# A change to a kernel

A Trainium2 kernel in raw Bass. Each change is traced through the code before it is run; then its result is given, and at the end why.

## The inputs

From the reference program:

~~~python
D_MODEL = 2048
BATCH = 1
SEQ = 512
DEPTH = 1
CHUNK = 64
Q_BLOCK = 128
D_MIX = D_MODEL
FOX_WIDTH = D_MIX // 2
GLA_WIDTH = D_MIX - FOX_WIDTH
FOX_HEAD_DIM = 128
FOX_HEADS = FOX_WIDTH // FOX_HEAD_DIM
GLA_HEADS = 4
GLA_DV = GLA_WIDTH // GLA_HEADS
GLA_DK = GLA_DV // 2
GLA_KEY_WIDTH = GLA_HEADS * GLA_DK
GLA_GATE_RANK = 16
GLA_GATE_TEMP = 16.0
D_FF = 4 * D_MODEL
N_MOD = 6
EPS = 1e-6
IN_SIZES = (FOX_WIDTH, FOX_WIDTH, FOX_WIDTH, FOX_HEADS,
            GLA_KEY_WIDTH, GLA_KEY_WIDTH, GLA_WIDTH, GLA_GATE_RANK, GLA_WIDTH)
IN_OFFSETS = tuple(int(o) for o in np.cumsum(IN_SIZES)[:-1])
D_IN_PROJ = int(sum(IN_SIZES))
kernel_name = "hymba_fox_gla_sandwich_adaln_block"
_drawn_inputs = setup_inputs
def setup_inputs(seed: int = 0) -> dict:
    key = jax.random.key(seed)
    ks = jax.random.split(key, 20)
    nrm = lambda k, shape, s: jax.random.normal(k, shape, jnp.float32) * s
    gain = lambda k, shape: 1.0 + nrm(k, shape, 0.02)
    L = DEPTH
    return {
        "x": nrm(ks[0], (BATCH, SEQ, D_MODEL), 1.0),
        "c": nrm(ks[1], (BATCH, D_MODEL), 1.0),
        "w_ada": nrm(ks[2], (L, D_MODEL, N_MOD * D_MODEL), 0.5 * D_MODEL ** -0.5),
        "b_ada": nrm(ks[3], (L, N_MOD * D_MODEL), 0.02),
        "g_pre_mix": gain(ks[4], (L, D_MODEL)),
        "g_post_mix": gain(ks[5], (L, D_MODEL)),
        "w_in": nrm(ks[6], (L, D_MODEL, D_IN_PROJ), D_MODEL ** -0.5),
        "b_fgate": 2.0 + nrm(ks[7], (L, FOX_HEADS), 0.1),
        "w_gla_a2": nrm(ks[8], (L, GLA_GATE_RANK, GLA_KEY_WIDTH), GLA_GATE_RANK ** -0.5),
        "b_gla_a2": nrm(ks[9], (L, GLA_KEY_WIDTH), 0.02),
        "g_fox_out": gain(ks[10], (L, FOX_HEADS, FOX_HEAD_DIM)),
        "g_gla_out": gain(ks[11], (L, GLA_HEADS, GLA_DV)),
        "w_out": nrm(ks[12], (L, D_MIX, D_MODEL), D_MIX ** -0.5),
        "g_pre_mlp": gain(ks[13], (L, D_MODEL)),
        "g_post_mlp": gain(ks[14], (L, D_MODEL)),
        "w_mlp_in": nrm(ks[15], (L, D_MODEL, D_FF), D_MODEL ** -0.5),
        "w_mlp_out": nrm(ks[16], (L, D_FF, D_MODEL), D_FF ** -0.5),
    }
def setup_inputs(seed=0):
    import zlib
    import numpy as np
    out = dict(_drawn_inputs(seed))
    spreads = {}
    factors = {'g_pre_mix': 6.624,
     'g_post_mix': 21.421,
     'b_fgate': 6.149,
     'b_gla_a2': 8.0,
     'g_fox_out': 200.0,
     'g_gla_out': 70.855,
     'g_pre_mlp': 84.828,
     'g_post_mlp': 106.097}
    for name, (base, spread) in spreads.items():
        noise = np.random.default_rng([zlib.crc32(name.encode()), seed]).standard_normal(out[name].shape)
        drawn = base * np.exp(spread * noise) if base else spread * noise
        out[name] = __import__('jax').numpy.asarray(drawn.astype(out[name].dtype))
    for name, factor in factors.items():
        out[name] = (out[name] * factor).astype(out[name].dtype)
    return out
~~~

## The kernel

This version passes the check below. Parts that the changes do not touch are left out, as marked.

~~~python
from contextlib import ExitStack
import numpy as np
import concourse.bass as bass
from concourse import mybir
F32 = mybir.dt.float32
F32R = mybir.dt.float32r
ALU = mybir.AluOpType
ACT = mybir.ActivationFunctionType
AX_X = mybir.AxisListType.X
P = 128
KIB = 1024
def build_block(nc, x, c, w_ada, b_ada, g_pre_mix, g_post_mix, w_in, b_fgate, w_gla_a2, b_gla_a2,
                g_fox_out, g_gla_out, w_out, g_pre_mlp, g_post_mlp, w_mlp_in, w_mlp_out, out):
    _, SEQ, D = x.shape
    KT = D // P
    TB = SEQ // P
    FOX_HEADS, FOX_DIM = g_fox_out.shape[1:]
    GLA_HEADS, GLA_DV = g_gla_out.shape[1:]
    RANK, GLA_KEYS = w_gla_a2.shape[1:]
# ... lines 20 to 35 left out
    TILES = 6
    FOX_GROUPS = FOX_HEADS // 2
    GROUPS = FOX_GROUPS + GLA_HEADS
    QA, QB, KA, KB, VA, VB = range(6)
    GK, GV0, GV1, GR0, GR1, GQ = range(6)
    GLA_TILES = TILES - 1
# ... lines 42 to 53 left out
    SHIFT_M, SCALE_M, GATE_M, SHIFT_F, SCALE_F, GATE_F = [n * D for n in range(6)]
    Q_GF = 1
    S_BLOCKS = KT // 4
    M_BLOCKS = 2 * S_BLOCKS
# ... lines 58 to 60 left out
    G_USED = F_USED + FOX_GROUPS * F_ITEMS
    F_IN = 32 * M_BLOCKS
    G_IN = F_IN + 32 * FOX_GROUPS * F_ITEMS // 2
    F_COL = M_BLOCKS
    G_COL = F_COL + FOX_GROUPS
# ... lines 66 to 72 left out
    with ExitStack() as ctx:
        base = 16512
        R_A = base
        R_B = R_A + 64 * KIB
        R_C = R_B + 32 * KIB
        R_G = R_C + 48 * KIB
        R_T = R_G + 12 * KIB
# ... lines 80 to 89 left out
        xn_t = at("xn_t", [P, KT, SEQ], R_B)
# ... lines 91 to 105 left out
        grp = at("grp", [P, TILES, SEQ], R_G)
        y = at("y", [P, TB, D], R_G)
        am_item = [at(f"am_item{s}", [P, 4, 512], (R_AD, R_AD + 8 * KIB, R_G, R_G + 8 * KIB)[s]) for s in range(4)]
        am_acc = [at(f"am_acc{s}", [P, 512], (R_T + 12 * KIB, R_T + 14 * KIB, R_C + 6 * KIB)[s]) for s in range(3)]
# ... lines 110 to 164 left out
        ones = small("ones", [P, P])
# ... lines 166 to 173 left out
        a2h = small("a2h", [RANK, P])
# ... lines 175 to 187 left out
        pair = [ctx.enter_context(nc.psum_tensor(f"pair{b}", [P, 2, 512], F32)) for b in range(4)]
        bank = [pair[b // 2][:, b % 2, :] for b in range(8)]
        BA, BB = bank[6], bank[7]
# ... lines 191 to 204 left out
        a2_in = sem("a2_in")
# ... lines 206 to 211 left out
        fill_in = [sem(f"fill_in{b}") for b in range(S_BLOCKS)]
# ... lines 213 to 224 left out
        ev_act = sem("ev_act")
# ... lines 226 to 234 left out
        x_tr = sem("x_tr")
        xt_act = sem("xt_act")
# ... lines 237 to 241 left out
        am_used = sem("am_used")
        am_sum = sem("am_sum")
        am_col = sem("am_col")
# ... lines 245 to 264 left out
        gla_z = sem("gla_z")
# ... lines 266 to 382 left out
        def out_psum(cg):
            return pair[(X, W)[cg // 2]][:, cg % 2, :]
        def quarters(dc):
            return y_t1[:, :, dc, :], y_t1[:, :, 2 + dc, :], y_t2[:, :, dc, :], y_t2[:, :, 2 + dc, :]
        PIECES = [(slice(h * HALF, (h + 1) * HALF), k) for h in range(2) for k in range(KT // 2)]
        PIECES += [(slice(0, SEQ), k) for k in range(KT // 2, KT)]
        N_PIECES, SECOND, N_SECOND = len(PIECES), KT // 2, KT
        def items_used(n):
            return AM_BLOCK * (n // 4) + 4 * (n % 4)
        SPLIT_UNITS = (1, 3, 5, 7)
        def gates_read(block):
            return 3 * block + 1
        def fill_read(u):
            return gates_read(u // 2) + 1 + u % 2 if u < MM_G - 1 else FILL_TILE + GLA_HEADS - 1
        FILL_TILE = gates_read(S_BLOCKS - 1) + 2
        def halves_of(i, part):
            return 3 * i + part + 1
        def tile_count(r, b):
            return r * (TILES - 1) + b + 1
        def gla_tile_count(r, b):
            return r * (GLA_TILES - 1) + (FOX_GROUPS + b + 1)
        def group_view(t):
            return t[:, 0:2 * TILES * P].rearrange("p (k n) -> p k n", k=2)
# ... lines 406 to 411 left out
        block = ctx.enter_context(nc.Block())
        @block.sync
        def _(sp):
# ... lines 415 to 417 left out
            def load_fox(r, mm, wait=True):
                if wait:
                    slot_free(r * MM_G + mm)
                dst = group_view(w_raw[mm % 2])
                for k in range(2):
                    src = w_in_t[:, 2 * mm + k, 0:3 * FOX_WIDTH].rearrange("p (s n) -> p s n", s=3)
                    to = dst[:, k, :].rearrange("p (s n) -> p s n", s=3)
                    for part in (slice(0, 2), slice(2, 3)):
                        sp.dma_start(to[:, part, :], src[:, part, bass.ds(r * 2 * P, 2 * P)])\
                            .then_inc(w_in_s[mm % 2], 16)
            def load_gla(h, mm):
                slot_free((FOX_GROUPS + h) * MM_G + mm)
                dst = group_view(w_raw[mm % 2])
                k = slice(2 * mm, 2 * mm + 2)
                for t, col, step, width in ((GK, GK_COL, GLA_DK, GLA_DK), (GV0, GV_COL, GLA_DV, GLA_DV)):
                    sp.dma_start(dst[:, :, t * P:t * P + width],
                                 w_in_t[:, k, bass.ds(h * step + col, width)]).then_inc(w_in_s[mm % 2], 16)
                for j in range(2):
                    sp.dma_start(dst[:, j, GR0 * P:GR0 * P + GLA_DV],
                                 w_in_t[:, 2 * mm + j, bass.ds(h * GLA_DV + GR_COL, GLA_DV)]).then_inc(w_in_s[mm % 2], 16)
# ... lines 438 to 440 left out
            def load_gq(f):
                sp.wait_ge(am_used, f * F_ITEMS + F_USED)
                for j in range(4):
                    src = w_in_t[:, bass.ds(f * 4 + j, 1), GQ_COL:GQ_COL + GLA_KEYS].rearrange("p o n -> p (o n)")
# ... lines 445 to 459 left out
            def load_m2(u, role):
                dst = v_raw[raw_at[u][role]]
                f_half, d_half = ((0, 0), (1, 0), (1, 1), (0, 1))[role]
                col = d_half * (D // 2) + unit_at[u][1] * 512
                for h, block in enumerate(blocks_of(unit_at[u][0])):
                    sp.dma_start(dst[:, h, :].rearrange("p (m n) -> p m n", m=2),
                                 w_m2_t[:, block, f_half, :, col:col + 512])\
# ... lines 467 to 476 left out
            def load_ada(summed, col_a, col_b):
                for u, col in enumerate((col_a, col_b)):
                    sp.wait_ge(ada_acc[u], summed)
                    sp.dma_start(ada0[u][:, :, :], w_ada_t[:, :, bass.ds(col, P)]).then_inc(ada_in[u], 16)
            def load_f(f, i):
                sp.wait_ge(am_used, f * F_ITEMS + (F_USED + i - 1))
                for part, col in enumerate((SCALE_F, SHIFT_F)):
                    sp.dma_start(af_item[i % 2][:, :, part, :],
                                 w_ada_t[:, 2 * i:2 * i + 2, bass.ds(f * 512 + col, 512)]).then_inc(am_in[i % 2], 16)
            def load_g(h, i):
                sp.wait_ge(am_used, h * G_ITEMS + (G_USED + i - 1))
                for part in range(2):
                    k = 4 * i + 2 * part
                    sp.dma_start(ag_item[i % 2][:, 2 * part:2 * part + 2, :],
                                 w_ada_t[:, k:k + 2, bass.ds(h * 512 + GATE_M, 512)]).then_inc(am_in[i % 2], 16)
            def load_g_rows(h, dst):
                for n, (row, col) in enumerate(((b_ada, GATE_M), (g_post_mix, 0))):
                    sp.dma_start(dst[:, n, :], row[0:1, bass.ds(h * 512 + col, 512)].to_broadcast([P, 512]))\
                        .then_inc(bg_in, 16)
            def load_gate(q, k, col, g_post):
                load_ada(q, k * 2 * P + col, k * 2 * P + col + P)
                sp.wait_ge(ada_col, q)
                sp.dma_start(bg_bc[:, 0, :], b_ada[0:1, bass.ds(k * 2 * P + col, 2 * P)].to_broadcast([P, 2 * P]))\
                    .then_inc(bg_in, 16)
                sp.dma_start(bg_bc[:, 1, :], g_post[0:1, bass.ds(k * 2 * P, 2 * P)].to_broadcast([P, 2 * P]))\
                    .then_inc(bg_in, 16)
            def load_am(n):
                if n >= 4:
                    sp.wait_ge(am_used, items_used(n - 3))
                block, i = divmod(n, 4)
                col = (SCALE_M, SHIFT_M)[block // S_BLOCKS] + block % S_BLOCKS * 512
                for half in range(2):
                    k = 4 * i + 2 * half
                    sp.dma_start(am_item[n % 4][:, 2 * half:2 * half + 2, :], w_ada_t[:, k:k + 2, col:col + 512])\
# ... lines 511 to 520 left out
            sp.dma_start(rows_c[:, :], c[0:1, :].rearrange("o (k p) -> (o k) p", p=P)).then_inc(c_in, 16)
            for t in range(TB):
                load_x(t)
            for block in range(S_BLOCKS):
                for n in range(4 * block, 4 * block + 4):
                    load_am(n)
                load_wm(block)
                for u in (2 * block, 2 * block + 1):
                    load_fill(u)
            load_fox(0, 0, wait=False)
            sp.dma_start(b_fg[32:40, :], b_fgate.rearrange("o h -> h o")).then_inc(bfg_in, 16)
            FOX_AFTER = {17: (1,), 23: (2,), 25: (3,), 28: (4,), 30: (5, 6), 31: (7,)}
            for n in range(16, 32):
                load_am(n)
                for mm in FOX_AFTER.get(n, ()):
                    load_fox(0, mm, wait=mm > 1)
            def load_cumb(f):
                sp.wait_ge(ev_act, 3 * f + 1)
                for n in range(2):
                    sp.dma_start(cumb[n][:, :], cum_dram[bass.ds(2 * f + n, 1), :].to_broadcast([P, SEQ]))\
                        .then_inc(cumb_in, 16)
            F_AT = {0: (0,), 1: (1,), 2: (2, 3), 4: (4,), 5: (5,), 6: (6,), 7: (7,)}
            G_AT = {0: 0, 1: 1, 4: 2, 5: 3}
            with sp.Fori(1, FOX_GROUPS) as r:
                for mm in range(MM_G):
                    load_fox(r, mm)
                    if mm == 1:
                        sp.wait_ge(cum_out, 16)
                        load_cumb(r - 1)
                    for i in F_AT.get(mm, ()):
                        load_f(r - 1, i)
                    if mm == 1:
                        load_gq(r - 1)
            for mm in range(MM_G):
                load_gla(0, mm)
                if mm == 0:
                    load_cumb(FOX_GROUPS - 1)
                for i in F_AT.get(mm, ()):
                    load_f(FOX_GROUPS - 1, i)
                if mm == 1:
                    load_gq(FOX_GROUPS - 1)
            with sp.Fori(0, GLA_HEADS - 1) as h:
                for mm in range(MM_G):
                    load_gla(h + 1, mm)
                    if mm == 0:
                        sp.wait_ge(ev_act, 3 * (FOX_GROUPS + h) + 1)
                        sp.dma_start(a2h[:, :], w_gla_a2[0, :, bass.ds(h * P, P)]).then_inc(a2_in, 16)
                    if mm in G_AT:
                        load_g(h, G_AT[mm])
                    if mm == 3:
                        sp.wait_ge(am_col, h + G_COL)
                        load_g_rows(h, ag_bc)
            sp.wait_ge(gla_z, GLA_HEADS - 1)
            sp.dma_start(a2h[:, :], w_gla_a2[0, :, (GLA_HEADS - 1) * P:GLA_HEADS * P]).then_inc(a2_in, 16)
            for cg in range(CG):
                for mm in range(MM_O):
                    load_out(cg, mm)
                    if cg < 2 and mm == 3:
                        for i in range(2 * cg, 2 * cg + 2):
                            load_g(GLA_HEADS - 1, i)
                    if cg == 0 and mm == 1:
                        sp.wait_ge(cat_hi, 4)
                        sp.wait_ge(cat_lo, 4)
                        load_g_rows(GLA_HEADS - 1, ag_bc_last)
                if cg == 2:
                    sp.wait_ge(am_col, G_COL + GLA_HEADS)
# ... lines 587 to 660 left out
        def _(pe):
# ... lines 662 to 665 left out
            def group_steps(r, first, slot, tiles):
                for k in range(KT):
# ... lines 668 to 675 left out
                    for b in range(tiles):
                        if k == 0 and first and b < GLA_HEADS:
                            pe.wait_ge(fill_park, b + 1)
                        elif k == 0 and not first:
                            pe.wait_ge((ev_act, ev_dve)[b % 2], r * 3 - 2 + b // 2)
                        cols = slice(b * P, b * P + P)
                        last = split_mm(bank[b][:, :], (hi[:, cols], lo[:, cols]),
# ... lines 683 to 691 left out
            def f_columns(f, gates=False):
                if gates:
                    pe.wait_ge(gq_used, KT)
                    for h in range(GLA_HEADS):
                        pe.matmul(BA[:, 8 + h:9 + h], gq_acc[:, h * P:h * P + P], ones[:, 0:1], start=True, stop=True)
                pe.wait_ge(am_used, f * F_ITEMS + (F_USED + F_ITEMS))
                for part in range(2):
                    for j in range(4):
                        last = pe.matmul(BA[:, 4 * part + j:4 * part + j + 1], af_acc[:, part, j * P:j * P + P],
                                         ones[:, 0:1], start=True, stop=True)
                last.then_inc(am_sum, 1)
            def g_rows(h, dst):
                pe.wait_ge(am_used, h * G_ITEMS + (G_USED + G_ITEMS))
                pe.matmul(dst[:, :], ones[:, :], gg[:, bass.ds(h * 512, 512)], start=True, stop=True).then_inc(am_sum, 1)
            def ada_rows(q, dst):
                pe.wait_ge(ada_acc[0], q + 1)
                pe.wait_ge(ada_acc[1], q + 1)
                pe.matmul(dst[:, 0:2 * P], ones[:, :], acc[:, :], start=True, stop=True).then_inc(ada_sum, 1)
            def fox_value(f, half):
                if half == 0:
                    pe.wait_ge(ev_act, 3 * f + 3)
                    pe.wait_ge(ev_dve, 3 * f + 3)
                else:
                    pe.wait_ge(am_col, f + F_COL)
                for t in range(TB):
                    last = pe.transpose((BB, BA)[half][:, t * P:t * P + P], grp[:, VA + half, t * P:t * P + P], ident[:, :])
                last.then_inc(fox_v_tr, 1)
            def fox_logit(f, j):
# ... lines 720 to 725 left out
                pe.matmul(BA[:, 0:(i + 1) * P], grp[:, q_tile, i * P:i * P + P], grp[:, k_tile, 0:(i + 1) * P],
# ... lines 727 to 758 left out
            def gla_slot(s, h, last_head=False):
                if s == 0:
                    pe.wait_ge(ev_act, 3 * (h + FOX_GROUPS) + 3)
                    pe.wait_ge(ev_dve, 3 * (h + FOX_GROUPS) + 3)
                    pe.wait_ge(a2_in, 16 * (h + 1))
                    pe.wait_ge(fox_out, 9 * FOX_GROUPS)
                    pe.wait_ge(fox_max, 8 * FOX_GROUPS)
                    pe.wait_ge(am_col, h + G_COL)
                    pe.matmul(BA[:, :], a2h[:, :], ga_t[:, :], start=True, stop=True).then_inc(gla_z, 1)
# ... lines 768 to 773 left out
                if s == 8:
                    pe.wait_ge(gla_kd, h + 1)
                    for t in range(TB):
                        last = pe.transpose(BA[:, t * P:t * P + P], g_e[:, t * P:t * P + P], ident[:, :])
                    last.then_inc(gla_k_tr, 1)
                if s in (10, 13):
# ... lines 780 to 783 left out
                    for n in range(4):
                        t, rows = (n + 4 * (s == 13)) // 2, slice(CHUNK * (n % 2), CHUNK * (n % 2) + CHUNK)
                        last = pe.matmul((BA, BB)[n % 2][:, (n // 2) * GLA_DV:(n // 2 + 1) * GLA_DV],
                                         kd_tok[rows, t, :], gv_tok[rows, t, :], start=True, stop=True)
                    last.then_inc(gla_u, 1)
                if s in (16, 17):
                    if s == 16:
                        pe.wait_ge(gla_state, 2 * h + 2)
                    for n in range(4):
                        ch = n + 4 * (s == 17)
                        rows = slice(CHUNK * (n % 2), CHUNK * (n % 2) + CHUNK)
                        last = pe.matmul((BA, BB)[s - 16][rows, (n // 2) * GLA_DV:(n // 2 + 1) * GLA_DV],
# ... lines 796 to 798 left out
                if s in (23, 24):
# ... lines 800 to 802 left out
                    for t in range(TB):
                        last = pe.transpose((BA, BB)[half][:, t * P:t * P + P],
                                            g_o[:, t, half * P:half * P + P], ident[:, :])
                    last.then_inc(gla_o_tr, 1)
                if s == 28 and not last_head:
                    pe.wait_ge(gla_cat, 2 * h + 1)
                    g_rows(h, BA)
            pe.wait_ge(consts, 1)
            pe.wait_ge(c_in, 16)
            pe.transpose(BB[:, 0:KT], rows_c[:, :], ident[0:KT, 0:KT]).then_inc(c_steps, 1)
            pe.wait_ge(rows_in, 16 * 9)
            pe.transpose(bank[5][:, 0:6 * KT], rows_a[:, :], ident[0:6 * KT, 0:6 * KT])
            pe.transpose(bank[5][:, 128:148], rows_b[:, :], ident[0:20, 0:20]).then_inc(rows_steps, 1)
            for k in range(KT):
                if k == 0:
                    pe.wait_ge(xn_ready, TB)
                    pe.wait_ge(rows_steps, COLS_READY)
                if k >= TILES:
                    pe.wait_ge(xt_act, k - TILES + 1)
                for t in range(TB):
                    last = pe.transpose(bank[k % TILES][:, t * P:t * P + P], x_raw[:, t, k * P:k * P + P], ident[:, :])
                last.then_inc(x_tr, 1)
            def sum_columns(block):
                pe.wait_ge(am_used, items_used(4 * block + 4))
                if block:
                    pe.wait_ge(am_col, block)
                for j in range(4):
                    col = block // S_BLOCKS * 4 + j
                    last = pe.matmul(BA[:, col:col + 1], am_acc[block % 3][:, j * P:j * P + P], ones[:, 0:1],
                                     start=True, stop=True)
                last.then_inc(am_sum, 1)
            sum_columns(0)
            pe.wait_ge(xt_act, KT)
            FILL_SUMS = {3: 1, 7: 2, 11: 3, 14: S_BLOCKS}
            def fill_unit(u):
                split = u in SPLIT_UNITS
                if split:
                    i = SPLIT_UNITS.index(u)
                    pe.wait_ge(fill_w_lo, i + 1)
                for k in (2 * u, 2 * u + 1):
                    if k in FILL_SUMS:
                        sum_columns(FILL_SUMS[k])
                    if split:
                        pe.wait_ge(fill_x_lo, 2 * i + k % 2 + 1)
                    for h in range(GLA_HEADS):
                        if split:
                            last = split_mm(bank[h][:, :], (fill_hi[i % 2][:, k % 2, h, :], fill_lo[u][:, k % 2, h, :]),
                                            (in_hi[:, k, :], in_lo[:, k, :]), k == 0, k == KT - 1)
                        else:
                            last = pe.matmul(bank[h][:, :], fill_w[u][:, k % 2, h, :], in_tmp[:, k, :],
                                             start=(k == 0), stop=(k == KT - 1))
                        if k == KT - 1:
                            last.then_inc(fill_used, 1)
                if u < MM_G - 1:
                    last.then_inc(fill_used, 1)
            for block in range(S_BLOCKS):
                pe.wait_ge(fill_in[block], 64)
                for k in range(4 * block, 4 * block + 4):
                    pe.wait_ge(fill_tmp, k + 1)
                    last = pe.matmul(BB[0:40, :], wm_raw[:, k, :], in_tmp[:, k, :], start=(k == 0), stop=(k == KT - 1))
                last.then_inc(fill_used, 1)
                fill_unit(2 * block)
                fill_unit(2 * block + 1)
            FOX_SUMS = {6: S_BLOCKS + 1, 14: S_BLOCKS + 2, 22: S_BLOCKS + 3}
            def start_slot(s):
                if s in FOX_SUMS:
                    sum_columns(FOX_SUMS[s])
                if s == 30:
                    pe.wait_ge(g_ready, 1)
                    pe.matmul(BA[0:40, 8:9], g_sum[:, :], ones[:, 0:1], start=True, stop=True).then_inc(misc_sum, 1)
            group_steps(0, True, start_slot, TILES)
# ... lines 874 to 880 left out
            def first_fox_slot(s):
                if s == 0:
                    pe.wait_ge(fz_steps, CUM_READY)
                    for t in range(TB):
                        last = pe.transpose(BA[:, t * FOX_HEADS:(t + 1) * FOX_HEADS],
# ... lines 886 to 891 left out
            group_steps(1, False, first_fox_slot, TILES)
            with pe.Fori(2, FOX_GROUPS) as r:
                group_steps(r, False, fox_slots(r - 1), TILES)
            group_steps(FOX_GROUPS, False, fox_slots(FOX_GROUPS - 1, gates=True), GLA_TILES)
            with pe.Fori(0, GLA_HEADS - 1) as h:
                group_steps(h + (FOX_GROUPS + 1), False, lambda s: gla_slot(s, h), GLA_TILES)
            def x1_transpose(n):
# ... lines 899 to 907 left out
                for t in range(cols.start // P, cols.stop // P):
                    last = pe.transpose(bank[4 + n % 4][:, t * P:t * P + P], y[:, t, k * P:k * P + P], ident[:, :])
                last.then_inc(x_tr, 1)
            TRANSPOSES_AT = {0: (2,), 1: (3,), 2: (4, 5), 3: (6,), 4: (7,), 6: (8,), 7: (9, 10)}
            TRANSPOSES_AT.update({n - 3: (n,) for n in range(11, N_PIECES)})
            def out_steps(cg):
# ... lines 914 to 918 left out
                for k, t in steps:
# ... lines 920 to 926 left out
                    if k == 0:
                        if cg == 0:
                            pe.wait_ge((ev_act, ev_dve)[t % 2], GROUPS * 3 - 2 + t // 2)
                        elif cg == 1:
                            pe.wait_ge(ev_act, GROUPS * 3)
# ... lines 932 to 934 left out
                        else:
                            pe.wait_ge(y_mul, (cg - 2) * TB + t + 1)
                            if cg == 2 and t == TB - 1:
                                pe.wait_ge(am_col, G_COL + GLA_HEADS)
# ... lines 939 to 941 left out
                    last = split_mm(bank[4 * (cg % 2) + t][:, :], (in_hi[:, k, cols], in_lo[:, k, cols]), (hi, lo),
# ... lines 943 to 947 left out
                    if cg == 1 and k == KT - 2 and t == 0:
                        pe.wait_ge(y_mul, TB)
                        g_rows(GLA_HEADS - 1, bank[3])
# ... lines 951 to 954 left out
            def first_mlp_in():
                for n, (cols, k) in enumerate(PIECES):
# ... lines 957 to 962 left out
                    for t in range(4):
                        last = split_mm(bank[t][:, cols], (hi[:, t * P:t * P + P], lo[:, t * P:t * P + P]),
# ... lines 965 to 972 left out
            def mlp_in(b):
# ... lines 974 to 976 left out
                for k, t in steps:
# ... lines 978 to 989 left out
                    last = split_mm(bank[4 * (b % 2) + t][:, :], (hi[:, t * P:t * P + P], lo[:, t * P:t * P + P]),
# ... lines 991 to 995 left out
                    if b % 2 and k == KT - 2 and t == 0 and b < LAST or b == LAST and k == KT - 5 and t == 0:
                        pe.wait_ge(h_relu, 4 * b)
                        ada_rows(Q_GF + b // 2, bank[3])
# ... lines 999 to 1053 left out
        def _(act):
# ... lines 1055 to 1061 left out
            def evict_fox(r):
                for b in range(0, TILES, 2):
                    act.wait_ge(tile_sum, tile_count(r, b))
                    act.activation(grp[:, b, :], bank[b][:, :], ACT.Copy,
                                   scale=FOX_DIM ** -0.5 if b == QA else 1.0).then_inc(ev_act, 1)
            def evict_gla(r):
                for b in range(0, GLA_TILES, 2):
# ... lines 1069 to 1072 left out
                    act.activation(grp[:, b, :], bank[b][:, :], ACT.Copy).then_inc(ev_act, 1)
# ... lines 1074 to 1089 left out
            def fox_slot(s, f):
                if s == 1:
# ... lines 1092 to 1095 left out
                    act.activation(fv_tok[:, 1, :, :], BA[:, :].rearrange("p (t d) -> p t d", t=TB), ACT.Copy)\
# ... lines 1097 to 1117 left out
            def fox_bias(f, j):
# ... lines 1119 to 1121 left out
                act.activation(bias[:, 0:(i + 1) * P], cumb[j // TB][:, 0:(i + 1) * P], ACT.Identity,
                               scale=-1.0, bias=cumq[:, i, bass.ds(head, 1)]).then_inc(fox_bias_ready, 1)
            def gla_slot(s, h):
# ... lines 1125 to 1141 left out
                if s == 9:
                    act.wait_ge(gla_k_tr, h + 1)
                    act.activation(kd_tok[:, :, :], BA[:, :].rearrange("p (t d) -> p t d", t=TB), ACT.Copy)\
                        .then_inc(gla_k_tok, 1)
                if s in (17, 18):
                    n = s - 17
                    act.wait_ge(gla_o, 2 * h + n + 1)
                    act.activation(g_o[:, 2 * n:2 * n + 2, :],
                                   (BA, BB)[n][:, :].rearrange("p (t d) -> p t d", t=2), ACT.Copy,
# ... lines 1151 to 1164 left out
                act.wait_ge(x_rstd, t + 1)
                act.activation(x_raw[:, t, :], x_raw[:, t, :], ACT.Copy, scale=rstd[:, t:t + 1]).then_inc(xn_ready, 1)
            for t in range(TB):
                act.wait_ge(x_in[t], 16)
                if t:
                    act.drain()
                act.activation(x_junk[:, :], x_raw[:, t, :], ACT.Square, accum_out=ss[:, t:t + 1]).then_inc(x_ss, 1)
            for t in range(TB // 2, TB):
                scale_x(t)
            for k in range(KT):
                act.wait_ge(x_tr, k + 1)
                act.activation(xn_t[:, k, :], bank[k % TILES][:, :], ACT.Copy).then_inc(xt_act, 1)
            def fill_operand(k):
                act.wait_ge(am_col, k // 4 + 1)
                act.activation(in_tmp[:, k, :], xn_t[:, k, :], ACT.Copy, scale=mod_a[:, k:k + 1]).then_inc(fill_tmp, 1)
            def first_hi(m):
                act.wait_ge(w_in_s[m], arrived_group(0, m))
                act.wait_ge(fill_used, fill_read(4 * m + 1))
                act.activation(group_view(w_hi[m]), group_view(w_raw[m]), ACT.Copy).then_inc(hi_done, 1)
            def modulate(k):
                act.wait_ge(am_col, S_BLOCKS + k // 4 + 1)
                act.wait_ge(fill_used, fill_read(k // 2))
                act.activation(in_tmp[:, k, :], xn_t[:, k, :], ACT.Identity, scale=mod_a[:, k:k + 1],
# ... lines 1188 to 1190 left out
            def park(h):
                act.wait_ge(fill_used, FILL_TILE + h)
                act.activation(gg[:, h * 512:h * 512 + 512], bank[h][:, :], ACT.Copy).then_inc(fill_park, 1)
            def fill_w_hi(u):
                i = SPLIT_UNITS.index(u)
                act.wait_ge(fill_in[u // 2], 64)
                if i > 1:
                    act.wait_ge(fill_used, fill_read(SPLIT_UNITS[i - 2]))
                act.activation(fill_hi[i % 2][:, :, :, :], fill_w[u][:, :, :, :], ACT.Copy).then_inc(fill_halves, 1)
            def fill_x_hi(k):
                act.wait_ge(fill_tmp, k + 1)
                act.activation(in_hi[:, k, :], in_tmp[:, k, :], ACT.Copy).then_inc(fill_halves, 1)
            for block in range(S_BLOCKS):
                units = [u for u in SPLIT_UNITS if u // 2 == block]
                fill_w_hi(units[0])
                for k in range(4 * block, 4 * block + 4):
                    fill_operand(k)
                for u in units:
                    if u != units[0]:
                        fill_w_hi(u)
                    fill_x_hi(2 * u)
                    fill_x_hi(2 * u + 1)
            first_hi(0)
            first_hi(1)
            modulate(0)
            park(0)
            modulate(1)
# ... lines 1218 to 1232 left out
            act.activation(cumq[:, :, :], BA[:, 0:TB * FOX_HEADS].rearrange("p (t h) -> p t h", t=TB), ACT.Copy)\
                .then_inc(fz_steps, 1)
            act.wait_ge(fz_steps, CUMQ_READY)
            def cat_half(k):
                if k < 12:
                    act.wait_ge(w_used, (GROUPS - 1) * MM_G + k // 2 + 1)
                    if k == 0:
                        act.wait_ge(fox_out, 9 * FOX_GROUPS)
# ... lines 1241 to 1251 left out
            with act.Fori(1, FOX_GROUPS) as r:
# ... lines 1253 to 1255 left out
            group(FOX_GROUPS, lambda s: fox_slot(s, FOX_GROUPS - 1), gla_view)
            fox_tiles_free(FOX_GROUPS - 1)
            evict_gla(FOX_GROUPS)
            def gla_group(h, last=False):
                group(h + (FOX_GROUPS + 1), lambda s: gla_slot(s, h), gla_view, last)
# ... lines 1261 to 1263 left out
                evict_gla(h + (FOX_GROUPS + 1))
# ... lines 1265 to 1279 left out
            def square_y(cg, t):
# ... lines 1281 to 1284 left out
                act.activation(y[:, t, cg * 512:cg * 512 + 512], bank[4 * (cg % 2) + t][:, :], ACT.Square,
# ... lines 1286 to 1302 left out
            def modulate_first(n):
                cols, k = PIECES[n]
                act.wait_ge(x_tr, KT + n + 1)
                act.activation(in_tmp[:, k, cols], bank[4 + n % 4][:, cols], ACT.Identity, scale=mod_a[:, k:k + 1],
# ... lines 1307 to 1344 left out
            def hidden(b):
# ... lines 1346 to 1348 left out
                for t in range(4):
# ... lines 1350 to 1354 left out
                    act.activation(tile, bank[4 * (b % 2) + t][:, :].rearrange("p (a n) -> p a n", a=2), ACT.Relu)\
# ... lines 1356 to 1456 left out
        def _(dve):
# ... lines 1458 to 1462 left out
            def evict_fox(r, tiles):
                for b in tiles:
                    if b < TILES - 1:
# ... lines 1466 to 1468 left out
                    if b == QB:
                        dve.tensor_scalar(grp[:, b, :], bank[b][:, :], FOX_DIM ** -0.5, None, ALU.mult)\
                            .then_inc(ev_dve, 1)
                    else:
                        dve.tensor_copy(grp[:, b, :], bank[b][:, :]).then_inc(ev_dve, 1)
            def evict_gla(r, h, tiles):
                for b in tiles:
                    if b == GQ:
                        dve.wait_ge(fill_park, GLA_HEADS)
                        dve.tensor_scalar(grp[:, b, :], gg[:, bass.ds(h * 512, 512)], v_col[:, bass.ds(h, 1)], None,
                                          ALU.add).then_inc(ev_dve, 1)
                    else:
                        dve.wait_ge(tile_sum, gla_tile_count(r, b))
                        dve.tensor_copy(grp[:, b, :], bank[b][:, :]).then_inc(ev_dve, 1)
# ... lines 1483 to 1496 left out
            def f_columns(f, gates):
                dve.wait_ge(am_sum, f + (F_COL + 1))
                if gates:
                    dve.tensor_copy(v_col[:, :], BA[:, 8:8 + GLA_HEADS])
                scale, shift = mod_a[:, bass.ds(f * 4, 4)], mod_b[:, bass.ds(f * 4, 4)]
                dve.tensor_tensor(shift, BA[:, 4:8], cols_a[:, bass.ds(f * 4 + C_SHF, 4)], ALU.add)
                dve.tensor_tensor(scale, BA[:, 0:4], cols_a[:, bass.ds(f * 4 + C_SCF, 4)], ALU.add)
                dve.drain()
                dve.tensor_tensor(scale, scale, cols_a[:, bass.ds(f * 4 + C_GPRE2, 4)], ALU.mult).then_inc(am_col, 1)
            def f_item(f, i, kk):
# ... lines 1507 to 1515 left out
                if kk == 1:
                    last.then_inc(am_used, 1)
            def gq_step(f, j):
# ... lines 1519 to 1521 left out
                dve.scalar_tensor_tensor(gq_acc[:, :], gq_item[:, j, :], mod_b[:, bass.ds(f * 4 + j, 1)], gq_acc[:, :],
                                         ALU.mult, ALU.add).then_inc(gq_used, 1)
            def g_item(h, i, half):
# ... lines 1525 to 1527 left out
                total = gg[:, bass.ds(h * 512, 512)]
# ... lines 1529 to 1537 left out
                if half == 1:
                    last.then_inc(am_used, 1)
            def g_rows(h, src, rows):
                dve.wait_ge(am_sum, h + (G_COL + 1))
                dve.wait_ge(bg_in, 32 * (h + 1))
                part = gg[:, bass.ds(h * 512, 512)]
                dve.tensor_tensor(part, src[:, :], rows[:, 0, :], ALU.add)
                dve.drain()
                dve.tensor_tensor(part, part, rows[:, 1, :], ALU.mult).then_inc(am_col, 1)
            def gate_row(q, k, src):
                dve.wait_ge(bg_in, 32 * (GLA_HEADS + k + 1))
                dve.wait_ge(ada_sum, q + 1)
                part = gg[:, bass.ds(k * 2 * P, 2 * P)]
# ... lines 1551 to 1556 left out
            def fox_slot(s, f, gates=False):
                if s % 3 == 0 and 3 <= s <= 24:
# ... lines 1559 to 1567 left out
                    dve.tensor_tensor_reduce(logit[:, 0:n], BA[:, 0:n], bias[:, 0:n], 1.0, MASKED,
# ... lines 1569 to 1601 left out
            def fox_store(f, j):
                i, head = j % TB, 2 * f + j // TB
                return dve.tensor_scalar(cat[:, bass.ds(head, 1), i * P:i * P + P].rearrange("p o n -> p (o n)"),
                                         BB[:, P:2 * P], cols_b[:, bass.ds(head + B_GFOX, 1)], None, ALU.mult)
            SIG_AT, SIG_MUL = (14, 21), 22
            def gla_slot(s, h, rows=None):
                if s == 0:
                    dve.drain()
                    dve.wait_ge(gla_z, h + 1)
                    dve.tensor_scalar(g_z[:, :], BA[:, :], cols_b[:, bass.ds(h + B_A2, 1)], None, ALU.add)
# ... lines 1612 to 1635 left out
                if s in (10, 13):
                    n0 = 4 * (s == 13)
                    dve.wait_ge(gla_u, 2 * h + 1 + (s == 13))
                    for n in range(n0, n0 + 4):
                        u = (BA, BB)[n % 2][:, (n - n0) // 2 * GLA_DV:((n - n0) // 2 + 1) * GLA_DV]
# ... lines 1641 to 1662 left out
                if s in (24, 25):
# ... lines 1664 to 1666 left out
                    row = cat[:, bass.ds(h * 2 + (FOX_HEADS + half), 1), :].rearrange("p o n -> p (o n)")
                    dve.scalar_tensor_tensor(row, (BA, BB)[half][:, :], cols_b[:, bass.ds(h * 2 + (B_GGLA + half), 1)],
# ... lines 1669 to 1671 left out
                if rows and s == 29:
                    g_rows(h, BA, rows)
# ... lines 1674 to 1680 left out
            def add_am(n):
                block, i = divmod(n, 4)
                total = am_acc[block % 3]
                dve.wait_ge(am_in[n % 4], 32 * (n // 4 + 1))
                if i == 0 and block >= 3:
                    dve.wait_ge(am_sum, block - 2)
                for j in range(4):
                    part = (total, am_odd)[j % 2][:, :]
                    item, c_k = am_item[n % 4][:, j, :], c_act[:, 4 * i + j:4 * i + j + 1]
                    if i or j > 1 or (j and block):
                        dve.wait_ge(am_used, items_used(n) + j - 1)
                    if i or j > 1:
                        dve.scalar_tensor_tensor(part, item, c_k, part, ALU.mult, ALU.add).then_inc(am_used, 1)
                    else:
                        dve.tensor_scalar(part, item, c_k, None, ALU.mult).then_inc(am_used, 1)
                if i == 3:
                    dve.wait_ge(am_used, items_used(n) + 4)
                    dve.tensor_tensor(total[:, :], total[:, :], am_odd[:, :], ALU.add).then_inc(am_used, 1)
# ... lines 1699 to 1703 left out
            dve.tensor_copy(cols_a[:, :], bank[5][:, 0:6 * KT])
            dve.tensor_copy(cols_b[:, :], bank[5][:, 128:148])
            dve.drain()
            for col in (C_SCM, C_SCF):
                last = dve.tensor_scalar(cols_a[:, col:col + KT], cols_a[:, col:col + KT], 1.0, None, ALU.add)
# ... lines 1709 to 1713 left out
            def fill_weights_lo(u):
                i = SPLIT_UNITS.index(u)
                dve.wait_ge(fill_halves, halves_of(i, 0))
                dve.tensor_tensor(fill_lo[u][:, :, :, :], fill_w[u][:, :, :, :], fill_hi[i % 2][:, :, :, :].bitcast(F32),
                                  ALU.subtract).then_inc(fill_w_lo, 1)
            def fill_pair_lo(u):
                i = SPLIT_UNITS.index(u)
                dve.wait_ge(fill_used, gates_read(u // 2))
                for j in range(2):
                    k = 2 * u + j
                    dve.wait_ge(fill_halves, halves_of(i, 1 + j))
                    dve.tensor_tensor(in_lo[:, k, :], in_tmp[:, k, :], in_hi[:, k, :].bitcast(F32),
                                      ALU.subtract).then_inc(fill_x_lo, 1)
            def first_lo(m):
                dve.wait_ge(hi_done, m + 1)
                dve.wait_ge(fill_used, fill_read(4 * m + 3))
                dve.tensor_tensor(group_view(w_lo[m]), group_view(w_raw[m]), group_view(w_hi[m]).bitcast(F32),
                                  ALU.subtract).then_inc(lo_done, 1)
            def mod_columns(block):
                k0 = block % S_BLOCKS * 4
                k = slice(k0, k0 + 4)
                def col(first):
                    return cols_a[:, first + k0:first + k0 + 4]
                dve.wait_ge(am_sum, block + 1)
                if block < S_BLOCKS:
                    dve.tensor_tensor(mod_a[:, k], BA[:, 0:4], col(C_SCM), ALU.add)
                    dve.drain()
                    dve.tensor_tensor(mod_a[:, k], mod_a[:, k], col(C_GPRE), ALU.mult).then_inc(am_col, 1)
                else:
                    dve.tensor_tensor(mod_b[:, k], BA[:, 4:8], col(C_SHM), ALU.add).then_inc(am_col, 1)
            def add_items(first, end):
                for n in range(first, end):
                    add_am(n)
            def modulated_pair(k):
                modulated_lo(k)
                modulated_lo(k + 1)
            scale_x(1)
            add_items(0, 4)
            mod_columns(0)
            fill_weights_lo(1)
            add_items(4, 6)
            fill_pair_lo(1)
            add_items(6, 8)
            mod_columns(1)
            add_items(8, 11)
            fill_weights_lo(3)
            fill_pair_lo(3)
            add_am(11)
            mod_columns(2)
            add_items(12, 14)
            fill_weights_lo(5)
            add_items(14, 16)
            fill_pair_lo(5)
            fill_weights_lo(7)
            add_am(16)
            mod_columns(3)
            add_items(17, 20)
            fill_pair_lo(7)
            add_am(20)
            mod_columns(S_BLOCKS)
            add_am(21)
            first_lo(0)
            modulated_pair(0)
            add_am(22)
            first_lo(1)
            modulated_pair(2)
            add_items(23, 25)
            split_lo(2, 0, group_view)
            mod_columns(S_BLOCKS + 1)
            add_am(25)
            modulated_pair(4)
            add_am(26)
            split_lo(3, 1, group_view)
            modulated_pair(6)
            add_am(27)
            split_lo(4, 0, group_view)
            mod_columns(S_BLOCKS + 2)
            add_am(28)
            modulated_pair(8)
            add_items(29, 31)
            split_lo(5, 1, group_view)
            modulated_pair(10)
            add_am(31)
            mod_columns(S_BLOCKS + 3)
            split_lo(6, 0, group_view)
            modulated_pair(12)
            split_lo(7, 1, group_view)
            modulated_pair(14)
            dve.tensor_tensor(g_prod[:, :, :], wm_raw[:, :, :],
                              mod_b[:, :].rearrange("p (k o) -> p k o", o=1).to_broadcast([P, KT, 40]), ALU.mult)
# ... lines 1804 to 1810 left out
            dve.tensor_tensor(g_col[:, :], BA[0:40, 8:9], b_fg[:, :], ALU.add)
# ... lines 1812 to 1822 left out
            dve.tensor_tensor_scan(f_z[32:40, :], ones[32:40, 0:1].to_broadcast([8, SEQ]), f_a[32:40, :], 0.0,
# ... lines 1824 to 1837 left out
            with dve.Fori(1, FOX_GROUPS) as r:
                group(r, lambda s: fox_slot(s, r - 1), group_view)
                fox_end(r - 1, evict_fox)
            group(FOX_GROUPS, lambda s: fox_slot(s, FOX_GROUPS - 1, gates=True), gla_view)
            fox_end(FOX_GROUPS - 1, lambda r, tiles: evict_gla(r, 0, tiles))
            def gla_group(h, last=False):
                group(h + (FOX_GROUPS + 1), lambda s: gla_slot(s, h, ag_bc), gla_view, last)
# ... lines 1845 to 1847 left out
                evict_gla(h + (FOX_GROUPS + 1), h + 1, (1, 3, 5))
# ... lines 1849 to 1860 left out
            def gain_y(cg, t):
                dve.wait_ge(y_sq, cg * TB + t + 1)
                cols = slice(cg * 512, cg * 512 + 512)
                dve.tensor_tensor(y[:, t, cols], bank[4 * (cg % 2) + t][:, :], gg[:, cols], ALU.mult).then_inc(y_mul, 1)
# ... lines 1865 to 1868 left out
            for cg in range(CG):
# ... lines 1870 to 1876 left out
                if cg < CG - 1:
                    split_lo(M_OUT + cg * MM_O + MM_O, 0)
                    if cg == 1:
                        g_rows(GLA_HEADS - 1, bank[3], ag_bc_last)
# ... lines 1881 to 1928 left out
            def modulate_piece(n):
                cols, k = PIECES[n]
                dve.wait_ge(x_tr, KT + n + 1)
                dve.tensor_scalar(in_tmp[:, k, cols], bank[4 + n % 4][:, cols], mod_a[:, k:k + 1], mod_b[:, k:k + 1],
# ... lines 1933 to 1968 left out
            for b in range(FBS):
                for mm in range(MM_O if b == 0 else 0, MM_O):
                    split_lo(M_MLP + b * MM_O + mm, mm % 2)
                    if mm == 0 and b and b % 2 == 0:
                        gate_row(Q_GF + b // 2 - 1, b // 2 - 1, bank[3])
# ... lines 1974 to 2055 left out
            for i in range(len(halves)):
                if i == 3:
                    gate_row(Q_GF + FBS // 2 - 1, FBS // 2 - 1, bank[3])
# ... lines 2059 to 2128 left out
        def _(pool):
# ... lines 2130 to 2140 left out
            pool.memset(ones[:, :], 1.0)
# ... lines 2142 to 2170 left out
            with pool.Fori(0, FOX_GROUPS - 1) as f:
                fox(f)
            fox(FOX_GROUPS - 1)
# ... lines 2174 to 2229 left out
_INS = ["x", "c", "w_ada", "b_ada", "g_pre_mix", "g_post_mix", "w_in", "b_fgate", "w_gla_a2", "b_gla_a2",
# ... lines 2231 to 2245 left out
~~~

## The check

Each version is built for the chip and then run in the instruction-level simulator with its race detector on. The run must end, and the outputs must be finite and agree with the reference within bounds. A version can fail by a data race, a semaphore race, a deadlock, NaN or inf, wrong values, a read of memory that it has not written, or a refusal by the build. The simulator fills memory that was never written with NaN and refuses most reads of bytes that still belong to an earlier tile.

## Change 1, to the kernel above

~~~diff
--- before.py
+++ after.py
@@ -389,7 +389,7 @@
         N_PIECES, SECOND, N_SECOND = len(PIECES), KT // 2, KT
         def items_used(n):
             return AM_BLOCK * (n // 4) + 4 * (n % 4)
-        SPLIT_UNITS = (1, 3, 5, 7)
+        SPLIT_UNITS = (1, 2, 3, 4, 5, 7)
         def gates_read(block):
             return 3 * block + 1
         def fill_read(u):
@@ -527,9 +527,8 @@
                 load_wm(block)
                 for u in (2 * block, 2 * block + 1):
                     load_fill(u)
-            load_fox(0, 0, wait=False)
             sp.dma_start(b_fg[32:40, :], b_fgate.rearrange("o h -> h o")).then_inc(bfg_in, 16)
-            FOX_AFTER = {17: (1,), 23: (2,), 25: (3,), 28: (4,), 30: (5, 6), 31: (7,)}
+            FOX_AFTER = {19: (0, 1), 23: (2,), 25: (3,), 26: (4,), 30: (5,), 31: (6, 7)}
             for n in range(16, 32):
                 load_am(n)
                 for mm in FOX_AFTER.get(n, ()):
@@ -813,6 +812,15 @@
             pe.wait_ge(rows_in, 16 * 9)
             pe.transpose(bank[5][:, 0:6 * KT], rows_a[:, :], ident[0:6 * KT, 0:6 * KT])
             pe.transpose(bank[5][:, 128:148], rows_b[:, :], ident[0:20, 0:20]).then_inc(rows_steps, 1)
+            def sum_columns(block):
+                pe.wait_ge(am_used, items_used(4 * block + 4))
+                if block:
+                    pe.wait_ge(am_col, block)
+                for j in range(4):
+                    col = block // S_BLOCKS * 4 + j
+                    last = pe.matmul(BA[:, col:col + 1], am_acc[block % 3][:, j * P:j * P + P], ones[:, 0:1],
+                                     start=True, stop=True)
+                last.then_inc(am_sum, 1)
             for k in range(KT):
                 if k == 0:
                     pe.wait_ge(xn_ready, TB)
@@ -822,17 +830,8 @@
                 for t in range(TB):
                     last = pe.transpose(bank[k % TILES][:, t * P:t * P + P], x_raw[:, t, k * P:k * P + P], ident[:, :])
                 last.then_inc(x_tr, 1)
-            def sum_columns(block):
-                pe.wait_ge(am_used, items_used(4 * block + 4))
-                if block:
-                    pe.wait_ge(am_col, block)
-                for j in range(4):
-                    col = block // S_BLOCKS * 4 + j
-                    last = pe.matmul(BA[:, col:col + 1], am_acc[block % 3][:, j * P:j * P + P], ones[:, 0:1],
-                                     start=True, stop=True)
-                last.then_inc(am_sum, 1)
-            sum_columns(0)
-            pe.wait_ge(xt_act, KT)
+                if k == KT - 3:
+                    sum_columns(0)
             FILL_SUMS = {3: 1, 7: 2, 11: 3, 14: S_BLOCKS}
             def fill_unit(u):
                 split = u in SPLIT_UNITS
@@ -861,6 +860,8 @@
                     pe.wait_ge(fill_tmp, k + 1)
                     last = pe.matmul(BB[0:40, :], wm_raw[:, k, :], in_tmp[:, k, :], start=(k == 0), stop=(k == KT - 1))
                 last.then_inc(fill_used, 1)
+                if block == 0:
+                    pe.wait_ge(xt_act, KT)
                 fill_unit(2 * block)
                 fill_unit(2 * block + 1)
             FOX_SUMS = {6: S_BLOCKS + 1, 14: S_BLOCKS + 2, 22: S_BLOCKS + 3}
@@ -1171,7 +1172,7 @@
                 act.activation(x_junk[:, :], x_raw[:, t, :], ACT.Square, accum_out=ss[:, t:t + 1]).then_inc(x_ss, 1)
             for t in range(TB // 2, TB):
                 scale_x(t)
-            for k in range(KT):
+            for k in range(KT - 2):
                 act.wait_ge(x_tr, k + 1)
                 act.activation(xn_t[:, k, :], bank[k % TILES][:, :], ACT.Copy).then_inc(xt_act, 1)
             def fill_operand(k):
@@ -1202,11 +1203,16 @@
                 act.activation(in_hi[:, k, :], in_tmp[:, k, :], ACT.Copy).then_inc(fill_halves, 1)
             for block in range(S_BLOCKS):
                 units = [u for u in SPLIT_UNITS if u // 2 == block]
-                fill_w_hi(units[0])
+                if block == S_BLOCKS - 1:
+                    act.wait_ge(xt_act, KT)
+                if block:
+                    fill_w_hi(units[0])
+                else:
+                    act.wait_ge(x_tr, KT)
                 for k in range(4 * block, 4 * block + 4):
                     fill_operand(k)
                 for u in units:
-                    if u != units[0]:
+                    if block == 0 or u != units[0]:
                         fill_w_hi(u)
                     fill_x_hi(2 * u)
                     fill_x_hi(2 * u + 1)
@@ -1747,35 +1753,44 @@
             def modulated_pair(k):
                 modulated_lo(k)
                 modulated_lo(k + 1)
+            def copy_x(k):
+                dve.wait_ge(x_tr, k + 1)
+                dve.tensor_copy(xn_t[:, k, :], bank[k % TILES][:, :]).then_inc(xt_act, 1)
             scale_x(1)
             add_items(0, 4)
             mod_columns(0)
+            copy_x(14)
+            copy_x(15)
+            add_items(4, 6)
             fill_weights_lo(1)
-            add_items(4, 6)
             fill_pair_lo(1)
             add_items(6, 8)
+            fill_weights_lo(2)
             mod_columns(1)
-            add_items(8, 11)
+            add_items(8, 10)
+            fill_pair_lo(2)
             fill_weights_lo(3)
             fill_pair_lo(3)
-            add_am(11)
+            add_items(10, 12)
+            fill_weights_lo(4)
             mod_columns(2)
             add_items(12, 14)
+            fill_pair_lo(4)
             fill_weights_lo(5)
-            add_items(14, 16)
+            add_am(14)
             fill_pair_lo(5)
+            add_am(15)
             fill_weights_lo(7)
-            add_am(16)
             mod_columns(3)
-            add_items(17, 20)
+            add_items(16, 20)
             fill_pair_lo(7)
+            first_lo(0)
             add_am(20)
             mod_columns(S_BLOCKS)
             add_am(21)
-            first_lo(0)
             modulated_pair(0)
+            first_lo(1)
             add_am(22)
-            first_lo(1)
             modulated_pair(2)
             add_items(23, 25)
             split_lo(2, 0, group_view)
@@ -1785,13 +1800,13 @@
             add_am(26)
             split_lo(3, 1, group_view)
             modulated_pair(6)
-            add_am(27)
+            add_items(27, 29)
             split_lo(4, 0, group_view)
             mod_columns(S_BLOCKS + 2)
-            add_am(28)
+            add_am(29)
             modulated_pair(8)
-            add_items(29, 31)
             split_lo(5, 1, group_view)
+            add_am(30)
             modulated_pair(10)
             add_am(31)
             mod_columns(S_BLOCKS + 3)
~~~

### Trace

1. Hunks in order.
- `SPLIT_UNITS` becomes (1, 2, 3, 4, 5, 7). This touches `fill_hi[i % 2]`, `fill_lo[u]`, `fill_halves`, `fill_w_lo` and `fill_x_lo`.
- SP: `load_fox(0, 0)` moves into `FOX_AFTER`, and mm 0 and 1 follow item 19. mm 4 moves to 26, mm 5 stays at 30, and mm 6 and 7 follow 31.
- PE: `sum_columns` is defined earlier, and `sum_columns(0)` runs after k = 13 of the x transposes.
- PE: `wait_ge(xt_act, KT)` moves behind the block 0 gate matmuls.
- ACT: it copies k = 0..13 only. It waits `x_tr` 16 before block 0 and `xt_act` 16 before block 3, and the block 0 `fill_w_hi` comes later.
- DVE: `copy_x(14)` and `copy_x(15)` are new and increment `xt_act`. Fill work and additions are reordered.

2. Do the `fill_halves` numbers still match? ACT order is w(1), x2, x3 = 1, 2, 3. Then w(2), x4, x5 = 4, 5, 6, and w(3), x6, x7 = 7, 8, 9. Then w(4) 10..12, w(5) 13..15 and w(7) 16..18. `halves_of(i, part)` = 3i+part+1 gives the same numbers for i = 0..5. DVE calls weights 1, 2, 3, 4, 5, 7 and pairs in the same order, so `fill_w_lo` i+1 and `fill_x_lo` 2i+k%2+1 match on PE.

3. Is `fill_hi` reused too early? i = 2 waits `fill_read(1)` = 3, i = 3 waits `fill_read(2)` = 5, i = 4 waits 6, and i = 5 waits `fill_read(4)` = 8. Each is the PE's last read of the unit two back. PE had waited on `fill_w_lo` for that unit, so DVE's read of the slot is covered too.

4. Is `fill_lo[2]` or `fill_lo[4]` a valid, free buffer? The allocation is in left-out lines and the diff does not alter it. Nothing more can be concluded.

5. Deadlock through the fill phase, block 1. DVE adds items 4..7, then `fill_weights_lo(2)` waits `fill_halves` 4. ACT reaches that after x3, needing only `fill_in[1]`. Its loads follow item 7, whose load waits for items 0..3 only, as far as the printed lines show. `mod_columns(1)` waits `am_sum` 2. PE gives it at k = 3 of unit 1, whose `fill_w_lo` 1 and `fill_x_lo` 1 are done.
Block 2: `fill_weights_lo(4)` needs ACT past `fill_used` 5, the end of unit 2. That unit's halves come from `fill_pair_lo(2)`, already done. `mod_columns(2)` needs k = 7 in unit 3, whose `fill_w_lo` 3 is done.
Block 3: `fill_weights_lo(7)` needs `fill_used` 8, the end of unit 4, with `fill_pair_lo(4)` done. `mod_columns(3)` needs k = 11 in unit 5, with weights 5 done. No cycle shows.

6. The later part. `first_lo(0)` now precedes `add_am(20)` and needs `hi_done` 1. ACT needs the mm 0 load, issued after item 19, which waits for item 15 only. Then `mod_columns(4)` needs k = 14 in unit 7, with `fill_w_lo` 6 and `fill_x_lo` already given. `load_fox(0, 4)` after item 26 needs slot mm 2, so presumably `split_lo(2)`, which sits after item 24. mm 5 after 30 needs `split_lo(3)`, after item 26. mm 6 needs `split_lo(4)`, after 28, and mm 7 needs `split_lo(5)`, after 29. All those items are already issued when SP blocks. The body of `slot_free` is left out.

7. `sum_columns(0)` amid the transposes writes BA, bank 6. Transposes use banks 0..5, so there is no overlap. It needs items 0..3, whose DVE work precedes any `copy_x`. DVE's `mod_columns(0)` needs `am_sum` 1, given after k = 13. PE reaches k = 13 on ACT's first 8 copies. No cycle.

8. ACT's block 0: `in_tmp` may share bytes with `x_raw`, but `act.wait_ge(x_tr, KT)` comes first. Blocks 0..2 read `xn_t` k = 0..11, ACT's own copies. Block 3 reads 14 and 15 behind `wait_ge(xt_act, KT)`. The total of 16 requires all 14 ACT and 2 DVE increments, so that wait is sound. PE's wait for 16 before `fill_unit(0)` is equally sound, and the gate matmuls before it write BB only.

9. Now the intermediate waits on `xt_act`. PE waits `xt_act` ≥ k − TILES + 1: k = 6 waits 1, k = 13 waits 8, k = 14 waits 9, k = 15 waits 10. Formerly only ACT incremented, so value 10 meant that copies 0..9 were done. Can a DVE increment arrive before the k = 15 wait is met?

10. `copy_x(14)` waits `x_tr` ≥ 15, meaning the k = 14 transposes finished. Those needed `xt_act` ≥ 9, hence ACT copies 0..8. Nothing requires ACT's copy 9. DVE's other preceding work is `mod_columns(0)`, which needs `sum_columns(0)` after k = 13 and brings no ACT copy beyond 7. So with ACT at 9, DVE can read bank 14 % 6 = 2, increment to 10, and release PE's wait of 10.

11. What does PE then do? For k = 15 it writes `bank[15 % 6]` = bank 3. ACT's copy of k = 9 reads `bank[9 % 6]` = bank 3. If DVE's increment was the tenth, that read need not be complete, and the Trainium skill's page "PSUM — Partial Sum Buffer" calls a TensorE write beside a ScalarE read of one bank and quadrant a collision. The wait of 10 can be met by ACT's tenth copy or DVE's first. No line orders them.

12. Does timing hide it? ACT starts copy 9 about when PE starts k = 14, and DVE begins only after those transposes, so ACT's increment would usually be first. That is a likely speed, not an ordering: the engines are independent, and no semaphore puts copy 9 before `copy_x(14)`. `copy_x(15)` is no further trouble, since it follows the k = 15 transposes and no later wait lies between 10 and 16.

13. Operands: `tensor_copy` of fp32 PSUM into SBUF on DVE is legal, and bank 2 or 3 is not rewritten before `xt_act` reaches 16.

14. Weighing: numbering, slot reuse and progress hold. Unseen `fill_lo` placement remains a risk. The concrete fault is `xt_act` shared by ACT and DVE while PE waits for the intermediate value 10. The detector is expected to report it as a semaphore race, with the bank 3 conflict as its consequence.

Verdict before the run: it fails with a semaphore race (chance of passing: 24 in 100).

### Result

The version failed with a semaphore race.

~~~text
SemaphoreRace: DVE (I-14463) increments semaphore 154:xt_act from 14 to 15 and is not ordered after PE (I-1942)'s wait for it >= 10, which can be met by Activation (I-12020) (incremented it to 10) and also by this update: on hardware the wait may pass after either.
~~~

## Trying a fix

Step 10 found it: DVE's 14-to-15 increment of `xt_act` is that of `copy_x(14)`, unordered against PE's k = 15 wait for 10, which Activation's tenth copy should meet. Waiting for all `KT` transposes puts both DVE increments after every intermediate PE wait.

~~~diff
--- before.py
+++ after.py
@@ -1755,5 +1755,5 @@
                 modulated_lo(k + 1)
             def copy_x(k):
-                dve.wait_ge(x_tr, k + 1)
+                dve.wait_ge(x_tr, KT)
                 dve.tensor_copy(xn_t[:, k, :], bank[k % TILES][:, :]).then_inc(xt_act, 1)
             scale_x(1)
~~~

`x_tr` reaches 16 only after PE passed its wait for 10, so neither DVE increment can stand in for an ACT copy. PE's k = 15 needs ACT's tenth copy and nothing later from DVE, so no cycle arises. The waits for 16 count all copies. The remaining risk is a hidden data race in the unprinted placement of `fill_lo[2]`, `fill_lo[4]` or the moved loads. Chance of passing: 72 in 100.

The patched version passed the check.

The pass confirms that with `dve.wait_ge(x_tr, KT)` no race and no other fault is left that the check can see; the patched version was not run on a chip. The patch cures the fault. It gives up the overlap of `copy_x(14)` with the k = 15 transposes. Beside the old wait for `x_tr`, a DVE wait for ten counts of `xt_act` would also do by the rule below; that was not run.

## Why change 1 failed

The rule behind the message: an update that could also meet a wait must be ordered after that wait, or after the increments it counted. Before the change, ACT alone incremented `xt_act`, so its program order made each count name the finished copies. On a chip, an early DVE increment would let PE write bank 3 beside ACT's read: a `PSUM_COLLISION`, with wrong data.

The trace in hindsight. Steps 9 to 11 decided it: the waits for 9 and 10 at k = 14 and 15, `copy_x(14)` free once `x_tr` is 15, and bank 3 shared by ACT copy 9 and the k = 15 transposes all recount. Step 12's timing was a guess, though in the failing run ACT did reach 14 before DVE's increment. Step 4 left `fill_lo[2]` and `fill_lo[4]` open, since their allocation is left out, and step 6 rested in part on the left-out body of `slot_free`. The patched version keeps those buffers and the moved loads, and its pass shows no fault in either and bears out the progress claims of steps 5 and 6, as far as the check sees. The message names only the semaphore, so the bank 3 overlap remains a consequence drawn from code.

To carry over. When a second engine comes to increment a semaphore, check each wait below the full total for an increment that it does not count and that is ordered neither after the wait nor after the increments that the wait counted. Waiting for the full total is sound, while a lower value no longer says which work is done unless the uncounted increments that could also meet the wait are ordered in one of these two ways.
